# A change to a kernel

A Trainium2 kernel in raw Bass. Each change is traced through the code before it is run; then its result is given, and at the end why.

## The inputs

From the reference program:

~~~python
D_MODEL = 1024
BATCH = 1
SEQ = 256
DEPTH = 1
N_MEM = 256
EPS = 1e-6
GLA_HEADS = 4
GLA_DK = D_MODEL // (2 * GLA_HEADS)
GLA_DV = D_MODEL // GLA_HEADS
GLA_RANK = 16
GLA_GATE_NORM = 16.0
GLA_CHUNK = 64
DSA_HEADS = 8
DSA_KV_HEADS = 2
DSA_HD = D_MODEL // DSA_HEADS
IDX_HEADS = 8
IDX_DIM = 64
TOPK_MAX = 256
Q_BLOCK = 128
REL_BUCKETS = 32
REL_MAX_DIST = 128
X_HEADS = 4
X_HD = D_MODEL // X_HEADS
N_BRANCH = 3
SPLIT_SIZES = (
    GLA_HEADS * GLA_DK,
    GLA_HEADS * GLA_DK,
    GLA_HEADS * GLA_DV,
    GLA_RANK,
    GLA_HEADS * GLA_DV,
    DSA_HEADS * DSA_HD,
    DSA_KV_HEADS * DSA_HD,
    DSA_KV_HEADS * DSA_HD,
    IDX_HEADS * IDX_DIM,
    IDX_DIM,
    IDX_HEADS,
    DSA_HEADS * DSA_HD,
    X_HEADS * X_HD,
    X_HEADS * X_HD,
    N_BRANCH * D_MODEL,
)
W_IN_COLS = 11352
NORM_EPS = 1e-6
GDN_HEADS = 4
GDN_HEAD_DIM = 128
GDN_WIDTH = GDN_HEADS * GDN_HEAD_DIM
GDN_CONV = 4
GDN_CHUNK = 64
NSA_HEADS = 8
NSA_KV_GROUPS = 2
NSA_HEAD_DIM = 64
def setup_inputs(seed=0):
    out = dict(first_inputs(seed))
    for name, value in second_inputs(seed + 1).items():
        if name != "x":
            out[name + "_2"] = value
    return out
def setup_inputs(seed=0):
    import zlib
    import numpy as np
    out = dict(_drawn_inputs(seed))
    spreads = {}
    factors = {'g_mem': 8.0,
     'mix_norm_gain_2': 6.759,
     'gdn_out_norm_gain_2': 8.0,
     'cmp_pos_k_2': 64.0,
     'cmp_pos_v_2': 64.0,
     'ffn_norm_gain_2': 16.561,
     'b_gla_a': 4.151,
     'g_gla': 3.576}
    for name, (base, spread) in spreads.items():
        noise = np.random.default_rng([zlib.crc32(name.encode()), seed]).standard_normal(out[name].shape)
        drawn = base * np.exp(spread * noise) if base else spread * noise
        out[name] = jnp.asarray(drawn.astype(out[name].dtype))
    for name, factor in factors.items():
        out[name] = (out[name] * factor).astype(out[name].dtype)
    return out
~~~

## The kernel

This version passes the check below. Parts that the changes do not touch are left out, as marked.

~~~python
import itertools
import math
from contextlib import ExitStack
import numpy as np
import concourse.bass as bass
from concourse import mybir
D = 1024
S = 256
KT = D // 128
TT = S // 128
H1, DK, DV, RANK = 4, 128, 256, 16
CH = 64
# ... lines 13 to 27 left out
EPS = 1e-6
NSLOT = 5
NHI = 3
SBUF = 53200
SPLIT = (NSLOT + NHI) * 2048 + 2 * KT * S
# ... lines 33 to 35 left out
    at = 0
# ... lines 37 to 46 left out
    def put(name, value, rows=128):
        at, width = CONST[name]
# ... lines 49 to 100 left out
def build(nc, A, consts, out):
    F = mybir.dt.float32
# ... lines 103 to 106 left out
    mm = nc.tensor.matmul
    act = nc.scalar.activation
    stt = nc.vector.scalar_tensor_tensor
    tsc = nc.vector.tensor_scalar
    tt_ = nc.vector.tensor_tensor
    ctx = ExitStack()
    with ctx:
        signals = {}
        def signal(name):
            if name not in signals:
                signals[name] = ctx.enter_context(nc.semaphore(name))
            return signals[name]
        R = mybir.dt.float32r
        def rounded(name, at, shape):
            with ExitStack() as over:
                if at:
                    over.enter_context(nc.sbuf_tensor(f"under_{name}", [128, at], F))
                return over.enter_context(nc.sbuf_tensor(name, shape, R))
        HI_AT = NSLOT * 2048
        H_AT = HI_AT + NHI * 2048
        w_lo = rounded("w_lo", 0, [128, NSLOT, 2048])
        w_hi = rounded("w_hi", HI_AT, [128, NHI, 2048])
        h_both = rounded("h_both", H_AT, [128, 2, KT, S])
        h_hi, h_lo = h_both[:, 0, :, :], h_both[:, 1, :, :]
# ... lines 131 to 165 left out
        cv_at, ns_at, v_tok_at, z2_at = region(12 * S), region(8 * S), region(TT * S), region(4 * S)
        mb_at, egc_at = region(TT * D), region(4 * S)
        nA_at, qkT_at = region(1024), region(1024)
        oT_lo_at = region(1024)
        Tm_at, TmT_at, zst_at = region(1024), region(1024), region(1024)
        nAm_at = (region(1024), region(1024))
        kcT_at, vcn_at, w2v_at = region(16), region(128), region(64)
# ... lines 173 to 178 stand in the diff
        oT_lo = rounded("oT_lo", SPLIT + oT_lo_at, [128, 4, S])
        m2_hi, m2_lo = (rounded(n, SPLIT + at, [128, KT, S]) for n, at in (("m2_hi", nA_at), ("m2_lo", ns_at)))
        f_hi, f_lo = (rounded(n, SPLIT + at, [128, FT, S]) for n, at in (("f_hi", second_at), ("f_lo", second_at + FT * S)))
        g_fin_at = second_at + 2 * FT * S
        f_spare_at = g_fin_at + D
        f_scale_at = f_spare_at + 1024
        assert f_scale_at + 512 <= ARENA
        ring = ctx.enter_context(nc.sbuf_tensor("ring", [128, NSLOT, 2048], F))
        ctx.enter_context(nc.sbuf_tensor("under_arena", [128, SPLIT - HI_AT], F))
# ... lines 188 to 194 left out
        x_mid = nc.dram_tensor("x_mid_rows", (TT, 128, D), F, kind="Internal").ap()
        def flat(off, n, rows=128):
            assert off + n <= ARENA
            return arena[0:rows, off:off + n]
        def tiled(off, a, b):
            return flat(off, a * b).rearrange("p (a b) -> p a b", a=a)
        def const(name):
            a, w = CONST[name]
            if a < CONST["bucket"][0]:
                return flat(kept_at + a, w)
            if a < CONST["lev"][0]:
                return flat(first_at + a - CONST["bucket"][0], w)
            return flat(second_at + a - CONST["lev"][0], w)
        ident = const("ident")
        diag3 = const("diag3")
        xres, xn = tiled(xres_at, TT, D), tiled(xn_at, TT, D)
        stat = flat(stat_at, 128)
        mhalf = flat(half_at, 1)
        par = flat(par_at, 160)
        gain = {"x": par[:, 0:8], "m": par[:, 8:16], "y": par[:, 16:24], "f": par[:, 24:32]}
# ... lines 215 to 221 left out
        sumsq, rstd, neg_max, p_sum, p_inv, var = (stat[:, 16 * i:16 * i + 16] for i in range(6))
# ... lines 223 to 256 left out
        ma, mb = xn, tiled(mb_at, TT, D)
# ... lines 258 to 277 left out
        kcT, vcn = flat(kcT_at, 16), flat(vcn_at, 128, 16)
        w2k, w2v = flat(w2k_at, 64), flat(w2v_at, 64)
        pc = tiled(second_at + CONST["cos"][0] - CONST["lev"][0], TT, 128)
        g_fin = flat(g_fin_at, D)
        gate_sum = [flat(probT_at + 256 * i, 256) for i in range(4)]
# ... lines 283 to 288 stand in the diff
            return v[:, k0:k1 if k1 is not None else v.shape[1], :]
        def piece(w, c0, n, at=0, k0=0, k1=None):
            v = rows_of(w, k0, k1)
            return (v[:, :, c0:c0 + n], v.shape[1], at)
# ... lines 293 to 304 left out
        for half in range(2):
# ... lines 306 to 351 left out
        def unit_size(name):
            if name.startswith("bn"):
                return 2048
            pieces, width = units[name]
            return pieces[0][1] * width
# ... lines 357 to 360 left out
        order = []
        splits = []
        unit_used = {}
        loaded = {}
        splits_by = {}
        def full(name):
            n = turns[name]
            return bank_full[n % 8], n // 8 + 1
        def read(name):
            n = turns[name]
            return bank_read[n % 8], n // 8 + 1
        def bank_of(name):
            return banks[turns[name] % 8]
# ... lines 374 to 386 left out
        def _(pe):
            loads = [0] * NSLOT
            def open_bank(name, wait=True):
                n = len(turns)
                turns[name] = n
                if n >= 8 and wait:
                    pe.wait_ge(bank_read[n % 8], n // 8)
                return banks[n % 8]
            def done(name, ins):
                ins.then_inc(full(name)[0], 1)
                splits_by[name] = len(splits)
            parts = [0]
            def part_done(name, ins):
                ins.then_inc(signal("part_done"), 1)
                parts[0] += 1
                unit_used[name] = (signal("part_done"), parts[0])
# ... lines 403 to 412 left out
            def split_unit(name, width):
                i = load_here(name)
                splits.append(name)
                pe.wait_ge(signal("w_split"), len(splits))
                m = unit_size(name)
                return tuple(w.rearrange("p (k c) -> p k c", c=width)
                             for w in (w_hi[:, (len(splits) - 1) % NHI, 0:m], w_lo[:, i, 0:m]))
            def three(o, stationary, moving, start, stop):
                (ah, al), (bh, bl) = stationary, moving
                mm(o, ah, bh, start=start, stop=False, skip_group_check=True)
                mm(o, ah, bl, start=False, stop=False, skip_group_check=True)
                return mm(o, al, bh, start=False, stop=stop, skip_group_check=True)
            h_parts, m_parts = (h_hi, h_lo), (m_hi, m_lo)
            def project_channels(name, x):
                wh, wl = split_unit(name, 256)
# ... lines 428 to 435 left out
            def project_channels_aside(name, both, high):
                wh, wl = split_unit(name, 256)
                for bank_name in (name, name + "x"):
                    open_bank(bank_name)
                for c, bank_name in enumerate((name, name + "x")):
                    s, o = slice(128 * c, 128 * c + 128), bank_of(bank_name)
                    for i in range(KT):
                        mm(o[:, :], wh[:, i, s], both[:, :, i, :], start=i == 0, stop=False, skip_group_check=True)
                        ins = mm(o[:, 0:256], wl[:, i, s], high[:, i, :], start=False, stop=i == KT - 1,
                                 skip_group_check=True)
                    done(bank_name, ins)
                unit_used[name] = full(name + "x")
            def project_channels_by_parts(name, x):
                bank = open_bank(name)
                for part, k0 in (("a", 0), ("b", 4)):
                    wh, wl = split_unit(name + part, 256)
# ... lines 452 to 460 left out
            def project_tokens(name, x):
                wh, wl = split_unit(name, 256)
# ... lines 463 to 470 left out
            def tokens_part(title, unit_name, x, k0, k1, last, tag=None, pair_ready=None, between=None):
                wh, wl = split_unit(unit_name, 512)
                for t in range(TT):
                    s = slice(128 * t, 128 * t + 128)
                    o = bank_of(f"{title}{t}")[:, :]
                    for k in range(k0, k1):
                        if tag is not None and t == 0:
                            pe.wait_ge(*read(f"T{tag}{k // 2}"))
                        if pair_ready is not None and t == 0 and k % 2 == 0:
                            pe.wait_ge(signal(pair_ready), k // 2 + 1)
                        ins = three(o, (x[0][:, k, s], x[1][:, k, s]), (wh[:, k - k0, :], wl[:, k - k0, :]),
                                    k == 0, k == last)
                    if k1 - 1 == last:
                        done(f"{title}{t}", ins)
                        unit_used[unit_name] = full(f"{title}{t}")
                    elif t == TT - 1:
                        part_done(unit_name, ins)
                    if between is not None and t == 0:
                        between()
            def rows_projection(name, x, tag, last_rows, between=None):
# ... lines 491 to 495 left out
                tokens_part(f"{name}1", f"{name}1a", x, 0, 4, KT - 1)
                tokens_part(f"{name}0", f"{name}0b", x, 4, 8, KT - 1, tag)
                tokens_part(f"{name}1", f"{name}1b", x, 4, 8, KT - 1, between=between)
            def wide_tokens(title, x, between=None, tag=None):
                for t in range(TT):
                    open_bank(f"{title}{t}")
                tokens_part(title, title + "a", x, 0, 4, KT - 1, tag)
# ... lines 503 to 515 stand in the diff
                for _ in range(n):
                    mm(bank[:, :], tile, tile.unsqueeze(1).broadcast_to([128, 4, 128]), start=True, stop=True)
            def transpose_tokens(tag, src, fill=0):
                for j in range(4):
                    bank = open_bank(f"T{tag}{j}")
                    if j == 0:
                        identity_products(bank, fill)
                for t in range(TT):
                    pe.wait_ge(signal(f"scaled_{tag}"), t + 1)
                    for j in range(4):
                        for kk in range(2):
                            k = 2 * j + kk
                            ins = nc.tensor.transpose(bank_of(f"T{tag}{j}")[:, 256 * kk + 128 * t:256 * kk + 128 * t + 128],
                                                      src[:, t, 128 * k:128 * k + 128], ident)
                        if t == TT - 1:
                            done(f"T{tag}{j}", ins)
            bank = open_bank("par0")
            pe.wait_ge(signal("zeros"), 1)
            identity_products(bank, 3, zeros)
            pe.wait_ge(signal("ident_in"), 16)
            pe.wait_ge(signal("params0"), 16 * 6)
            done("par0", nc.tensor.transpose(bank[:, 0:38], par_rows[0][0:38, :], ident[0:38, 0:38]))
# ... lines 538 to 544 stand in the diff
            bank = open_bank("ik2")
            mm(bank[0:64, 0:256], ident[64:128, 64:128], smallT[64:128, :], start=True, stop=True)
            for t in range(TT):
                ins = nc.tensor.transpose(bank[:, 256 + 8 * t:264 + 8 * t], iwT[:, 128 * t:128 * t + 128],
                                          ident[32:40, 32:40])
# ... lines 550 to 726 left out
            for s, (kind, b, c) in enumerate(merge_slots):
# ... lines 728 to 731 left out
                def between():
# ... lines 733 to 735 left out
                        branch_ready(1, 4)
                    if s == 11:
                        transpose_wide("1", merged, (0, 1))
                wide_tokens(f"{kind}{b}{c}", h_parts if kind == "sg" else (y_hi[b], y_lo[b]), between)
# ... lines 740 to 749 stand in the diff
            bank = open_bank("gtok")
            for t in range(TT):
                ins = nc.tensor.transpose(bank[:, 56 * t:56 * t + 56], gateT[:, 128 * t:128 * t + 128], ident[0:56, 0:56])
            done("gtok", ins)
            project_channels("c1", h_parts)
            project_channels("c2", h_parts)
            pe.wait_ge(signal("consts2"), 16)
# ... lines 757 to 808 left out
            pe.wait_ge(signal("squares"), 4)
# ... lines 810 to 877 left out
            def nsa_logits(p):
# ... lines 879 to 881 left out
                for a, e, q0, k1 in ((0, 128, 0, 128), (128, 384, 128, 256)):
                    for g in range(2):
                        i, half = 2 * p + g, slice(64 * g, 64 * g + 64)
# ... lines 885 to 891 left out
            def nsa_out(r):
                bank = open_bank(f"no{r}")
                outs = [bank[64 * g:64 * g + 64, 0:256] for g in range(2)]
                for b in range(2):
                    for q in range(2):
                        for g in range(2):
# ... lines 898 to 901 left out
                            mm(outs[g][:, 128 * q:256], v_tok[:, q, v0:v0 + 64],
                               nprobT[i % 4][:, 256 * q:256 + 128 * q], start=b == 0 and q == 0, stop=False,
                               skip_group_check=True)
# ... lines 905 to 914 left out
            def gdn_chunk(c):
                t, r = c // 2, 64 * (c % 2)
                if c > 0:
                    pe.wait_ge(*read(f"gs{c - 1}"))
                    pe.wait_ge(*read("wt1"))
                    bank = open_bank(f"ws{c}")
                    for h in range(4):
                        ins = mm(bank[r:r + 64, 128 * h:128 * h + 128], wT[:, 8 * (c % 2) + 4 * t + h, :],
                                 gstate[c - 1][:, 128 * h:128 * h + 128], start=True, stop=True)
                    done(f"ws{c}", ins)
# ... lines 925 to 1018 left out
            def gdn_out():
# ... lines 1020 to 1022 left out
                for t in range(TT):
                    bank = open_bank(f"gd{t}")
                    for h, c in itertools.product(range(4), range(2)):
                        r = slice(64 * c, 64 * c + 64)
                        mm(bank[r, 128 * h:128 * h + 128], qkT[r, 4 * t + h, :], v_new[r, 4 * t + h, :],
                           start=h == 0, stop=False, skip_group_check=True)
                for t in range(TT):
                    for h in range(4):
                        for c in (2 * t, 2 * t + 1):
                            if c > 0:
                                r = 64 * (c % 2)
                                ins = mm(bank_of(f"gd{t}")[r:r + 64, 128 * h:128 * h + 128], egc[:, h, 64 * c:64 * c + 64],
# ... lines 1035 to 1048 stand in the diff
                tokens_part(f"{name}{c}", f"{name}{c}", x, 0, 4, 3, None, pair_ready, between)
            pe.wait_ge(*read("no3"))
            def gdn_transposes():
                pe.wait_ge(*read("gd1"))
# ... lines 1053 to 1087 left out
            def gate_up_part(j, half):
                name, k0 = f"gu{j}{half}", 0 if half == "a" else 4
                wh, wl = split_unit(name, 512)
                for k in range(k0, k0 + 4):
                    if j == 0:
                        pe.wait_ge(*read(f"Tf{k // 2}"))
                    for c in (0, 2, 3, 1):
# ... lines 1095 to 1098 left out
                        ins = mm(o[:, 0:256], wl[:, k - k0, w], h_hi[:, k, :], start=False, stop=k == KT - 1,
                                 skip_group_check=True)
# ... lines 1101 to 1132 left out
        def _(sp):
# ... lines 1134 to 1136 left out
            for i, name in enumerate(order):
# ... lines 1138 to 1151 left out
                else:
                    dst = ring[:, s, 0:unit_size(name)].rearrange("p (k c) -> p k c", c=width)
# ... lines 1154 to 1185 left out
                if name == "sg11b":
                    sp.wait_ge(*full("do3"))
                    sp.dma_start(g_post, A["g_post"].broadcast_to([128, D])).then_inc(signal("g_post_in"), 16)
                if name == "wo1b":
                    sp.wait_ge(*unit_used["bo11b"])
                    sp.dma_start(xres, A["x"][0].rearrange("(t p) d -> p t d", p=128)).then_inc(signal("x_again"), 16)
                    sp.dma_start(flat(second_at, NCONST - CONST["lev"][0]), consts[:, CONST["lev"][0]:NCONST])\
                      .then_inc(signal("consts2"), 16)
                if name == "c2":
                    sp.wait_ge(signal("x_mid"), 4)
                    sp.dma_start(x_mid.rearrange("t p d -> p t d"), xres).then_inc(signal("x_mid_out"), 16)
                if name == "w2o0a":
                    sp.wait_ge(*full("no3"))
                    sp.dma_start(xres, x_mid.rearrange("t p d -> p t d")).then_inc(signal("x_mid_back"), 16)
# ... lines 1200 to 1210 left out
            def step(ins):
                count[0] += 1
                ins.then_inc(signal(name), 1)
                eng.wait_ge(signal(name), count[0])
# ... lines 1215 to 1226 left out
        def _(sc):
# ... lines 1228 to 1234 left out
            def squares(tag, src, col, t, wait):
                sc.wait_ge(*wait)
                act(probT[:, 0:2, :].rearrange("p a b -> p (a b)"), src[:, t, :], ACT.Square,
                    accum_out=sumsq[:, col + t:col + t + 1]).then_inc(signal(f"sumsq_{tag}"), 1)
                sc.wait_ge(signal(f"sumsq_{tag}"), t + 1)
            square_count = {}
            def half_squares(tag, src, col, c, t):
                n = square_count[tag] = square_count.get(tag, 0) + 1
                i = col + 2 * c + t
                act(probT[:, c, :], src, ACT.Square, accum_out=sumsq[:, i:i + 1]).then_inc(signal(f"sumsq_{tag}"), 1)
                sc.wait_ge(signal(f"sumsq_{tag}"), n)
            high_count = [0]
            def highs(n):
                while high_count[0] < min(n, len(splits)):
                    k = high_count[0]
                    name = splits[k]
                    m = unit_size(name)
# ... lines 1252 to 1258 stand in the diff
                highs(splits_by[name] + 2)
                sc.wait_ge(*full(name))
            def bank_reader(name):
                return bank_read[turns[name] % 8]
            def copy(name, dst, src=None, scale=None, inc=None):
                bank_ready(name)
                src = bank_of(name)[:, :] if src is None else src
                act(dst, src, ACT.Copy, scale=1.0 if scale is None else scale).then_inc(inc or bank_reader(name), 1)
            def high_of_transposed(tag, hi, columns=range(4)):
                for j in columns:
                    sc.wait_ge(*full(f"T{tag}{j}"))
                    for kk in range(2):
                        k = 2 * j + kk
                        ins = act(hi[:, k, :], bank_of(f"T{tag}{j}")[:, 256 * kk:256 * kk + 256], ACT.Copy,
                                  scale=gain[tag][:, k:k + 1])
                    ins.then_inc(signal(f"high_{tag}"), 1)
# ... lines 1275 to 1281 left out
            def tanh(user, src, bank=None, wait=None, inc=None, n=512):
# ... lines 1283 to 1290 left out
                act(tnh[:, i % 2, 0:n], src, ACT.Tanh, scale=0.5).then_inc(inc or signal("tanh_done"), 1)
# ... lines 1292 to 1304 left out
            act(ikT[0], bank_of("ik2")[0:64, 0:256], ACT.Copy).then_inc(signal("ik2"), 1)
# ... lines 1306 to 1308 left out
            for i, name in enumerate(("is00", "is01", "is10", "is11", "is12", "is13")):
# ... lines 1310 to 1312 left out
                act(relu[:, i % 2, :], bank_of(name)[:, :], ACT.Relu).then_inc(bank_reader(name), 1)
# ... lines 1314 to 1392 left out
            def branch_high(b, j, src):
                act(pair(y_hi[b], j), pair(src, j), ACT.Copy).then_inc(signal(f"y{b}_high"), 1)
# ... lines 1395 to 1408 left out
            def high_of_rows(tag, hi, columns):
                for j in columns:
                    bank_ready(f"T{tag}{j}")
                    act(pair(hi, j), bank_of(f"T{tag}{j}")[:, :], ACT.Copy, scale=0.5).then_inc(signal(f"high_{tag}"), 1)
            highs(splits_by["zd3"] + 3)
            for s, (kind, b, c) in enumerate(merge_slots):
# ... lines 1415 to 1423 left out
                if 1 <= s <= DH:
                    i = s - 1
                    if i >= 3:
                        sc.wait_ge(*full(f"do{(i - 3) // 2}"))
                    sc.wait_ge(*full(f"dp{i}"))
                    act(probT[:, i % 3, 0:384], bank_of(f"dp{i}")[:, 0:384], ACT.Copy).then_inc(bank_reader(f"dp{i}"), 1)
# ... lines 1430 to 1436 left out
                    high_of_rows("1", mg_hi, (2, 3))
            for c in range(2):
                for t in range(TT):
                    if (c, t) == (0, 1):
# ... lines 1441 to 1453 stand in the diff
            for j in range(6):
                copy(f"c{j}", raw[:, 2 * j:2 * j + 2, 3:S + 3], bank_of(f"c{j}")[:, :].rearrange("p (a b) -> p a b", a=2))
                if j == 0:
                    bank_ready("gtok")
                    act(tok.rearrange("p a b -> p (a b)"), bank_of("gtok")[:, 0:112], ACT.Tanh, scale=0.5)\
# ... lines 1459 to 1463 left out
                if j == 2:
# ... lines 1465 to 1468 left out
                    act(cols[:, :, 8:12], gc[:, :, 4:8], ACT.Exp).then_inc(bank_reader("gc"), 1)
# ... lines 1470 to 1475 left out
            def square_of(j):
                sc.wait_ge(signal("silu_done"), j + 1)
                act(pair(sq, j), pair(cv, j), ACT.Square).then_inc(signal("squares"), 1)
# ... lines 1479 to 1486 left out
            act(nA, nA, ACT.Exp, scale=-1.0).then_inc(signal("d_exp"), 1)
# ... lines 1488 to 1493 left out
            def hidden_tanh():
# ... lines 1495 to 1497 left out
                act(pc[:, :, 0:30], hb, ACT.Tanh, scale=0.5).then_inc(signal("hid_tanh"), 1)
# ... lines 1499 to 1507 left out
            def level_copy(n):
                for t in range(TT):
                    copy(f"lz{n}{t}", zst[:, 4 * t:4 * t + 4, :].rearrange("p a b -> p (a b)"), bank_of(f"lz{n}{t}")[:, 0:256])
                if n > 1:
                    for t in range(TT):
# ... lines 1513 to 1523 stand in the diff
                    sc.wait_ge(*full(f"no{(i - 4) // 4}"))
                copy(f"np{i}", nprobT[i % 4], bank_of(f"np{i}")[:, 0:384])
            def compressed_copies():
                sc.wait_ge(signal("x_mid_out"), 16)
# ... lines 1528 to 1562 left out
            for t in range(TT):
                if t == 0:
                    sc.wait_ge(*full("xt51"))
                copy(f"u{t}", u_tok[:, 4 * t:4 * t + 4, :].rearrange("p a b -> p (a b)"))
# ... lines 1567 to 1574 stand in the diff
                for h in range(4):
                    ins = act(tnh[:, 0, 0:128], bank_of(f"gd{t}")[:, 128 * h:128 * h + 128], ACT.Square,
                              scale=a_cols[:, t, h:h + 1], accum_out=sumsq[:, 8 + 4 * t + h:9 + 4 * t + h])
                    if 4 * t + h < 7:
# ... lines 1579 to 1582 left out
            for j in range(2):
                sc.wait_ge(*read(f"gt{j}"))
                act(pair(z2_hi, j), pair(z2, j), ACT.Copy).then_inc(signal("z2_high"), 1)
# ... lines 1586 to 1593 left out
            def ffn_high(j):
                sc.wait_ge(signal("gated"), j + 1)
                act(pair(f_hi, j), prob[:, j % 2, :], ACT.Copy).then_inc(signal("f_high"), 1)
            def low_tokens(name, dst, j):
# ... lines 1598 to 1600 left out
                act(dst, bank_of(name)[:, 256:512], ACT.Copy).then_inc(signal("low_tokens"), 1)
# ... lines 1602 to 1616 left out
        def _(gp):
            step = stepper(gp, "pool_step")
            step(gp.memset(mhalf, -0.5))
            def rsqrt_mean(tag, col, n, width, count=1):
                gp.wait_ge(signal(f"sumsq_{tag}"), count)
                step(nc.gpsimd.tensor_scalar(var[:, col:col + n], sumsq[:, col:col + n], 1 / width, EPS, ALU.mult, ALU.add))
                nc.gpsimd.tensor_tensor(rstd[:, col:col + n], var[:, col:col + n], mhalf.broadcast_to([128, n]), ALU.pow)\
                    .then_inc(signal(f"rstd_{tag}"), 1)
            def rsqrt_first(tag, col, t, n):
                gp.wait_ge(signal(f"sumsq_{tag}"), n)
                step(nc.gpsimd.tensor_scalar(var[:, col + t:col + t + 1], sumsq[:, col + t:col + t + 1], 1 / D, EPS,
                                             ALU.mult, ALU.add))
            def rsqrt_second(tag, col, t, n):
                i = slice(col + 2 + t, col + 3 + t)
                gp.wait_ge(signal(f"sumsq_{tag}"), n)
                step(nc.gpsimd.tensor_scalar(var[:, i], sumsq[:, i], 1 / D, var[:, col + t:col + t + 1], ALU.mult, ALU.add))
                nc.gpsimd.tensor_tensor(rstd[:, i], var[:, i], mhalf, ALU.pow).then_inc(signal(f"rstd_{tag}"), 1)
# ... lines 1634 to 1637 left out
            gp.wait_ge(signal("relu_used"), 6)
            gp.memset(attT, 0.0).then_inc(signal("att_zero"), 1)
            for h in range(H1):
                rsqrt_mean("g", 8 + 2 * h, 2, DV, h + 1)
            def bias_and_pen(h):
                if h == 0:
                    gp.wait_ge(signal("toep_in"), 16 * DH)
                    gp.wait_ge(signal("pen_ready"), 1)
                if h >= 2:
                    gp.wait_ge(*read(f"dl{h - 2}"))
                nc.gpsimd.tensor_tensor(bias_pen[:, h % 2, 0:128], toep[:, h, 128:256], pen[:, 0:128], ALU.add)
                nc.gpsimd.tensor_tensor(bias_pen[:, h % 2, 128:384], toep[:, h, :], pen[:, 128:384], ALU.add)\
                    .then_inc(signal("bias_pen"), 1)
            for h in range(DH):
                bias_and_pen(h)
            rsqrt_first("wo", 4, 0, 1)
# ... lines 1654 to 1662 stand in the diff
            nc.gpsimd.memset(raw[:, :, 0:3], 0.0).then_inc(signal("conv_pad"), 1)
            gp.wait_ge(signal("egc"), 2)
            gp.wait_ge(signal("decay2"), 1)
            gp.wait_ge(signal("silu_done"), 2)
            nc.gpsimd.tensor_tensor(egc, egc, cv[:, 0:4, :], ALU.mult).then_inc(signal("q_decayed"), 1)
            gp.wait_ge(*read("ss"))
            nc.gpsimd.tensor_tensor(norm_cols, norm_cols, mhalf.broadcast_to([128, 16]), ALU.pow)\
                .then_inc(signal("norm_cols"), 1)
            def rope_cos(name, a, n):
                gp.wait_ge(*full(name))
# ... lines 1673 to 1677 left out
            def level_mask(n):
                if n >= 2:
                    gp.wait_ge(*full(f"lz{n - 2}1" if n > 2 else "t01"))
                    gp.wait_ge(signal("T_start"), 1)
                m = const("lev")[:, CH * n:CH * n + CH].unsqueeze(1).broadcast_to([128, 8, CH])
                nc.gpsimd.tensor_tensor(nAm[n % 2], nA, m, ALU.mult).then_inc(signal("level_mask"), 1)
            gp.wait_ge(signal("nA_ready"), 1)
# ... lines 1685 to 1687 left out
            gp.wait_ge(*read("qg1"))
# ... lines 1689 to 1699 left out
        def _(ve):
# ... lines 1701 to 1705 left out
            def reader(name):
                return bank_read[turns[name] % 8]
            low_count = [0]
            def lows(n):
# ... lines 1710 to 1718 stand in the diff
                lows(splits_by[name] + 2)
                ve.wait_ge(*full(name))
            def low_of_pair(b, j, src):
                ve.wait_ge(signal(f"y{b}_high"), j + 1)
                tt_(pair(y_lo[b], j), pair(src, j), pair(y_hi[b], j).bitcast(F), ALU.subtract)\
                    .then_inc(signal(f"y{b}_split"), 1)
            def low_of_rows(tag, lo, hi, columns):
                for j in columns:
                    ve.wait_ge(signal(f"high_{tag}"), j + 1)
                    stt(pair(lo, j), bank_of(f"T{tag}{j}")[:, :], 0.5, pair(hi, j).bitcast(F), ALU.mult, ALU.subtract)\
                        .then_inc(reader(f"T{tag}{j}"), 1)
            def rstd_of(tag, col, t):
                ve.wait_ge(signal(f"rstd_{tag}"), t + 1)
                return rstd[:, col + t:col + t + 1]
            def scale_tile(tag, dst, src, col, t):
                r = rstd_of(tag, col, t)
                tsc(dst[:, t, :], src[:, t, :], r, None, ALU.mult).then_inc(signal(f"scaled_{tag}"), 1)
# ... lines 1736 to 1738 left out
            def low_of_transposed(tag, lo, hi, columns=range(4)):
                for j in columns:
                    ve.wait_ge(signal(f"high_{tag}"), j + 1)
                    for kk in range(2):
                        k = 2 * j + kk
                        ins = stt(lo[:, k, :], bank_of(f"T{tag}{j}")[:, 256 * kk:256 * kk + 256], gain[tag][:, k:k + 1],
                                  hi[:, k, :].bitcast(F), ALU.mult, ALU.subtract)
                    ins.then_inc(reader(f"T{tag}{j}"), 1)
            def twice_silu(name, dst):
# ... lines 1748 to 1751 left out
                stt(dst, tnh[:, i % 2, :], 1.0, bank_of(name)[:, :], ALU.add, ALU.mult).then_inc(reader(name), 1)
            nc.vector.memset(zeros, 0.0).then_inc(signal("zeros"), 1)
            scale_tile("x", xn, xres, 0, 0)
            ve.wait_ge(*full("par0"))
# ... lines 1756 to 1915 left out
            def causal_scores(pre, i, scale, add):
                name = f"{pre}l{i}"
                bank_ready(name)
                rows, slots = causal_rows[pre]
# ... lines 1920 to 1926 left out
            def sparse_gate(j):
                ve.wait_ge(*full(f"do{j}"))
                stt(pair(zd, j), bank_of(f"do{j}")[:, :], 0.5, pair(zd, j), ALU.mult, ALU.mult).then_inc(reader(f"do{j}"), 1)
# ... lines 1930 to 1944 left out
            def merge(b, c):
                for t in range(TT):
                    name = f"bo{b}{c}{t}"
                    whole = merged[:, t, 512 * c:512 * c + 512]
                    dst = whole if b == 0 else relu[:, t, :]
                    ve.wait_ge(*full(name))
# ... lines 1951 to 1981 left out
            def wo_gain(c, t):
                s = slice(512 * c, 512 * c + 512)
                ve.wait_ge(signal("sumsq_wo"), 2 * c + t + 1)
                tt_(xn[:, t, s], bank_of(f"wo{c}{t}")[:, :], g_post[:, s], ALU.mult).then_inc(reader(f"wo{c}{t}"), 1)
            def x_in_the_middle(t):
                r = rstd_of("wo", 6, t)
                for c in range(2):
                    s = slice(512 * c, 512 * c + 512)
# ... lines 1990 to 2008 stand in the diff
                tt_(alpha, bank_of("gtok")[:, 0:112].rearrange("p (t c) -> p t c", t=TT)[:, :, 4:8],
                    dt_bias.unsqueeze(1).broadcast_to([128, TT, 4]), ALU.add).then_inc(reader("gtok"), 1)
                tsc(cols[:, :, 0:4], tok[:, :, 0:4], 0.5, 0.5, ALU.mult, ALU.add)
                step(tsc(gate_tok, tok[:, :, 32:56], 0.5, 0.5, ALU.mult, ALU.add))
                ve.wait_ge(signal("alpha_ln"), 1)
                step(tsc(alpha, alpha, 0.0, None, ALU.max))
# ... lines 2015 to 2017 left out
            def decays():
# ... lines 2019 to 2033 left out
                tsc(nA, nA, 0.0, None, ALU.max).then_inc(signal("d_min"), 1)
            def silu_of(j):
# ... lines 2036 to 2038 left out
                stt(pair(cv, j), tnh[:, i % 2, :], 1.0, pair(cv, j), ALU.add, ALU.mult).then_inc(signal("silu_done"), 1)
            ve.wait_ge(signal("conv_pad"), 1)
            ve.wait_ge(signal("consts2"), 16)
# ... lines 2042 to 2122 left out
            for kv in range(2):
                bank_ready(f"sh{kv}")
                for g in range(2):
                    for q in range(2):
                        r = slice(64 * q, 64 * q + 64)
                        t_ = bank_of(f"sh{kv}")[r, 256 * g:256 * g + 256].rearrange("p (n s) -> p s n", s=16)
                        dst = cblk[kv][r, :, 15 * g:15 * g + 15]
# ... lines 2130 to 2253 left out
            def nsa_branch(c, t):
                title = f"bn{c}{t}"
# ... lines 2256 to 2270 left out
            def gdn_branch(c, t):
                title = f"bg{c}{t}"
# ... lines 2273 to 2290 left out
            def add_residual(c, t):
                title = f"w2o{c}{t}"
# ... lines 2293 to 2371 left out
~~~

## The check

Each version is built for the chip and then run in the instruction-level simulator with its race detector on. The run must end, and the outputs must be finite and agree with the reference within bounds. A version can fail by a data race, a semaphore race, a deadlock, NaN or inf, wrong values, a read of memory that it has not written, or a refusal by the build. The simulator fills memory that was never written with NaN and refuses most reads of bytes that still belong to an earlier tile.

## Change 1, to the kernel above

~~~diff
--- before.py
+++ after.py
@@ -173,6 +173,7 @@
         for at in (xq_at, mk_at, mv_at, zg_at, zd_at, zx_at, gq_at, gv_at, raw_at, oT_lo_at, nAm_at[0], z2_at, nA_at, ns_at,
                    second_at, second_at + FT * S):
             assert at % 128 == 0
+        r_hi, r_lo = (rounded(n, SPLIT + at, [128, KT, S]) for n, at in (("r_hi", cv_at), ("r_lo", nA_at)))
         z2_hi = rounded("z2_hi", SPLIT + nAm_at[0], [128, 4, S])
         z2_lo = rounded("z2_lo", SPLIT + z2_at, [128, 4, S])
         oT_hi = rounded("oT_hi", SPLIT + raw_at + 2048, [128, 4, S])
@@ -283,6 +284,8 @@
         up_sum = [flat(f_spare_at + 256 * i, 256) for i in range(4)]
         gate_pair, up_pair = (tiled(at, 2, 512) for at in (probT_at, f_spare_at))
         scale_diag, scale_row = tiled(f_scale_at, TT, 128), flat(f_scale_at + 256, S)
+        scaled_rows = tiled(Tm_at, KT, S)
+        y_diag, y_row = tiled(zst_at, TT, 128), flat(zst_at + 256, S)
         w1, w2 = A["w_in"][0], A["w_in_2"][0]
         def rows_of(w, k0=0, k1=None):
             v = w.rearrange("(k p) c -> p k c", p=128)
@@ -503,13 +506,13 @@
                 if between is not None:
                     between()
                 tokens_part(title, title + "b", x, 4, 8, KT - 1, tag)
-            def high_parts_first(o, wh, wl, tag):
+            def high_parts_first(o, wh, wl, tag, low_ready):
                 for i in range(KT):
                     pe.wait_ge(signal(f"high_{tag}"), i // 2 + 1)
                     mm(o, wh[:, i, :], h_hi[:, i, :], start=i == 0, stop=False, skip_group_check=True)
                     mm(o, wl[:, i, :], h_hi[:, i, :], start=False, stop=False, skip_group_check=True)
                 for i in range(KT):
-                    pe.wait_ge(*read(f"T{tag}{i // 2}"))
+                    pe.wait_ge(*low_ready(i // 2))
                     ins = mm(o, wh[:, i, :], h_lo[:, i, :], start=False, stop=i == KT - 1, skip_group_check=True)
                 return ins
             def identity_products(bank, n, tile=ident):
@@ -538,7 +541,7 @@
             transpose_tokens("x", xn)
             wh, wl = split_unit("small", 128)
             bank = open_bank("small")
-            done("small", high_parts_first(bank[:, 0:256], wh, wl, "x"))
+            done("small", high_parts_first(bank[:, 0:256], wh, wl, "x", lambda j: read(f"Tx{j}")))
             unit_used["small"] = full("small")
             project_channels_by_parts("iq0", h_parts)
             pe.wait_ge(*read("small"))
@@ -740,10 +743,51 @@
                 if 2 <= s <= DH and s % 2 == 0:
                     sparse_out(s // 2 - 1)
             rows_projection("wo", (mg_hi, mg_lo), "1", lambda: transpose_wide("1", merged, (2, 3)))
-            transpose_tokens("y", xn, 4)
+            def transpose_middle(t):
+                for c in range(2):
+                    bank = open_bank(f"Ty{2 * t + c}")
+                    pe.wait_ge(signal("x_mid"), 2 * t + c + 1)
+                    for kk in range(4):
+                        k = 4 * c + kk
+                        ins = nc.tensor.transpose(bank[:, 128 * kk:128 * kk + 128], xres[:, t, 128 * k:128 * k + 128], ident)
+                    done(f"Ty{2 * t + c}", ins)
+            def middle_scales():
+                pe.wait_ge(signal("consts2"), 16)
+                pe.wait_ge(signal("y_diag"), 1)
+                bank = open_bank("yb")
+                done("yb", mm(bank[:, 0:256], const("ones").broadcast_to([128, 128]),
+                              y_diag.rearrange("p a b -> p (a b)"), start=True, stop=True))
+            def first_gate():
+                transpose_middle(0)
+                o = [open_bank(f"ma0{t}")[:, :] for t in range(TT)]
+                weights = []
+                for half in range(2):
+                    weights.append(split_unit(f"ma0{'ab'[half]}", 512))
+                    for k in range(4 * half, 4 * half + 4):
+                        wh, wl = (w[:, k % 4, :] for w in weights[half])
+                        pe.wait_ge(signal("high_raw"), k + 1)
+                        mm(o[0], r_hi[:, k, 0:128], wh, start=k == 0, stop=False, skip_group_check=True)
+                        mm(o[0], r_hi[:, k, 0:128], wl, start=False, stop=False, skip_group_check=True)
+                transpose_middle(1)
+                for k in range(KT):
+                    pe.wait_ge(signal("low_raw"), k + 1)
+                    ins = mm(o[0], r_lo[:, k, 0:128], weights[k // 4][0][:, k % 4, :], start=False, stop=k == KT - 1,
+                             skip_group_check=True)
+                done("ma00", ins)
+                for k in range(KT):
+                    if k == 4:
+                        part_done("ma0a", ins)
+                        middle_scales()
+                    pe.wait_ge(signal("low_raw"), KT + k + 1)
+                    ins = three(o[1], (r_hi[:, k, 128:256], r_lo[:, k, 128:256]),
+                                [w[:, k % 4, :] for w in weights[k // 4]], k == 0, k == KT - 1)
+                done("ma01", ins)
+                unit_used["ma0b"] = full("ma01")
+            first_gate()
+            wide_tokens("ma1", (r_hi, r_lo))
             wh, wl = split_unit("beta", 56)
             bank = open_bank("ba")
-            done("ba", high_parts_first(bank[0:56, 0:256], wh, wl, "y"))
+            done("ba", high_parts_first(bank[0:56, 0:256], wh, wl, "y", lambda j: (signal("split_y"), j + 1)))
             unit_used["beta"] = full("ba")
             project_channels("c0", h_parts)
             pe.wait_ge(*read("ba"))
@@ -1035,14 +1079,19 @@
                                          gstate[c - 1][:, 128 * h:128 * h + 128], start=False, stop=True,
                                          skip_group_check=True)
                     done(f"gd{t}", ins)
+            def gate_part(name, half, between=None):
+                if half == 0:
+                    for t in range(TT):
+                        open_bank(f"{name}{t}")
+                tokens_part(name, f"{name}{'ab'[half]}", h_parts, 4 * half, 4 * half + 4, KT - 1, between=between)
             gdn_state(0)
-            wide_tokens("ma0", h_parts, lambda: gdn_chunk(1))
+            gate_part("mb0", 0, lambda: gdn_chunk(1))
             gdn_state(1)
-            wide_tokens("ma1", h_parts, lambda: gdn_chunk(2))
+            gate_part("mb0", 1, lambda: gdn_chunk(2))
             gdn_state(2)
-            wide_tokens("mb0", h_parts, lambda: gdn_chunk(3))
+            gate_part("mb1", 0, lambda: gdn_chunk(3))
             gdn_out()
-            wide_tokens("mb1", h_parts)
+            gate_part("mb1", 1)
             def merge_part(name, c, x, pair_ready=None, between=None):
                 for t in range(TT):
                     open_bank(f"{name}{c}{t}")
@@ -1252,7 +1301,12 @@
                     sc.wait_ge(*loaded[name])
                     if k >= NHI:
                         sc.wait_ge(*unit_used[splits[k - NHI]])
-                    act(w_hi[:, k % NHI, 0:m], ring[:, order.index(name) % NSLOT, 0:m], ACT.Copy)\
+                    at = 0
+                    if name == "ma0b":
+                        at = m // 2
+                        act(w_hi[:, k % NHI, 0:at], ring[:, order.index(name) % NSLOT, 0:at], ACT.Copy)\
+                            .then_inc(signal("w_high_first"), 1)
+                    act(w_hi[:, k % NHI, at:m], ring[:, order.index(name) % NSLOT, at:m], ACT.Copy)\
                         .then_inc(signal("w_high"), 1)
                     high_count[0] += 1
             def bank_ready(name):
@@ -1441,13 +1495,39 @@
                         highs(splits_by["wo01"] + 3)
                     bank_ready(f"wo{c}{t}")
                     half_squares("wo", bank_of(f"wo{c}{t}")[:, :], 4, c, t)
-            squares("y", xres, 2, 0, (signal("x_mid"), 2))
-            square_count["y"] = 1
-            for c in range(2):
-                sc.wait_ge(signal("x_mid"), c + 3)
-                half_squares("y", xres[:, 1, 512 * c:512 * c + 512], 0, c, 1)
-            high_of_transposed("y", h_hi)
+            def high_of_middle(t):
+                for c in range(2):
+                    sc.wait_ge(*full(f"Ty{2 * t + c}"))
+                    for kk in range(4):
+                        k = 4 * c + kk
+                        act(r_hi[:, k, 128 * t:128 * t + 128], bank_of(f"Ty{2 * t + c}")[:, 128 * kk:128 * kk + 128], ACT.Copy,
+                            scale=gain["y"][:, k:k + 1]).then_inc(signal("high_raw"), 1)
+            def middle_gate(name, t):
+                sc.wait_ge(*full(f"{name}{t}"))
+                c = int(name[2])
+                act(ma[:, t, 512 * c:512 * c + 512], bank_of(f"{name}{t}")[:, :], ACT.Tanh, scale=rstd[:, 2 + t:3 + t])\
+                    .then_inc(bank_reader(f"{name}{t}"), 1)
+            high_of_middle(0)
+            for t in range(TT):
+                squares("y", xres, 2, t, (signal("x_mid"), 2 * t + 2))
+            high_of_middle(1)
+            highs(splits_by["ma00"] + 1)
+            for t in range(TT):
+                sc.wait_ge(signal("rstd_y"), t + 1)
+            middle_gate("ma0", 0)
+            sc.wait_ge(*full("yb"))
+            act(y_row, bank_of("yb")[:, 0:256], ACT.Copy).then_inc(bank_reader("yb"), 1)
+            highs(splits_by["ma00"] + 2)
+            middle_gate("ma0", 1)
+            for j in range(4):
+                sc.wait_ge(*read(f"Ty{2 + j // 2}"))
+                for k in (2 * j, 2 * j + 1):
+                    ins = act(h_hi[:, k, :], scaled_rows[:, k, :], ACT.Copy, scale=gain["y"][:, k:k + 1])
+                ins.then_inc(signal("high_y"), 1)
             step(act(a_pos, a_log, ACT.Exp))
+            highs(splits_by["ma10"] + 2)
+            for t in range(TT):
+                middle_gate("ma1", t)
             copy("ba", gateT, bank_of("ba")[0:56, 0:256])
             def conv_tanh(j):
                 tanh(f"conv{j}", pair(cv, j), wait=(signal("conv_done"), j + 1))
@@ -1513,11 +1593,11 @@
                         copy(f"tm{n}{t}", Tm[:, 4 * t:4 * t + 4, :].rearrange("p a b -> p (a b)"),
                              bank_of(f"tm{n}{t}")[:, 0:256])
             def merge_gate(name):
-                dst, c = (ma, mb)[name[1] == "b"], int(name[2])
+                c = int(name[2])
                 for t in range(TT):
                     title = f"{name}{t}"
                     bank_ready(title)
-                    act(dst[:, t, 512 * c:512 * c + 512], bank_of(title)[:, :], ACT.Tanh, scale=0.5)\
+                    act(mb[:, t, 512 * c:512 * c + 512], bank_of(title)[:, :], ACT.Tanh, scale=0.5)\
                         .then_inc(bank_reader(title), 1)
             def nsa_copy(i):
                 if i >= 4:
@@ -1567,8 +1647,6 @@
             for c in range(2):
                 copy(f"wt{c}", wT[:, 8 * c:8 * c + 8, :].rearrange("p a b -> p (a b)"))
             nsa_step(15)
-            merge_gate("ma0")
-            merge_gate("ma1")
             merge_gate("mb0")
             for t in range(TT):
                 bank_ready(f"gd{t}")
@@ -1654,9 +1732,11 @@
             rsqrt_first("wo", 4, 1, 2)
             rsqrt_second("wo", 4, 0, 3)
             rsqrt_second("wo", 4, 1, 4)
-            rsqrt_mean("y", 2, 1, D, 1)
-            rsqrt_first("y", 0, 1, 2)
-            rsqrt_second("y", 0, 1, 3)
+            for t in range(TT):
+                i = slice(2 + t, 3 + t)
+                gp.wait_ge(signal("sumsq_y"), t + 1)
+                step(nc.gpsimd.tensor_scalar(var[:, i], sumsq[:, i], 4 / D, 4 * EPS, ALU.mult, ALU.add))
+                nc.gpsimd.tensor_tensor(rstd[:, i], var[:, i], mhalf, ALU.pow).then_inc(signal("rstd_y"), 1)
             gp.wait_ge(signal("consts2"), 16)
             gp.dma_start(w2k, A["cmp_w2_k_2"][0]).then_inc(signal("w2_in"), 16)
             gp.dma_start(w2v, A["cmp_w2_v_2"][0]).then_inc(signal("w2_in"), 16)
@@ -1710,9 +1790,13 @@
                 while low_count[0] < min(n, len(splits)):
                     k = low_count[0]
                     name = splits[k]
-                    i, m = order.index(name) % NSLOT, unit_size(name)
+                    i, m, at = order.index(name) % NSLOT, unit_size(name), 0
+                    if name == "ma0b":
+                        at = m // 2
+                        ve.wait_ge(signal("w_high_first"), 1)
+                        tt_(w_lo[:, i, 0:at], ring[:, i, 0:at], w_hi[:, k % NHI, 0:at].bitcast(F), ALU.subtract)
                     ve.wait_ge(signal("w_high"), k + 1)
-                    tt_(w_lo[:, i, 0:m], ring[:, i, 0:m], w_hi[:, k % NHI, 0:m].bitcast(F), ALU.subtract)\
+                    tt_(w_lo[:, i, at:m], ring[:, i, at:m], w_hi[:, k % NHI, at:m].bitcast(F), ALU.subtract)\
                         .then_inc(signal("w_split"), 1)
                     low_count[0] += 1
             def bank_ready(name):
@@ -1990,19 +2074,44 @@
                     ve.wait_ge(*read(f"wo{c}{t}"))
                     stt(xres[:, t, s], xn[:, t, s], r, xres[:, t, s], ALU.mult, ALU.add).then_inc(signal("x_mid"), 1)
             ve.wait_ge(signal("g_post_in"), 16)
-            for t in range(TT):
-                bank_ready(f"wo0{t}")
-                wo_gain(0, t)
-            lows(splits_by["wo11"] + 2)
+            bank_ready("wo00")
+            wo_gain(0, 0)
+            lows(splits_by["wo01"] + 3)
+            ve.wait_ge(*full("wo01"))
+            wo_gain(0, 1)
             ve.wait_ge(signal("x_again"), 16)
             wo_gain(1, 0)
             x_in_the_middle(0)
             wo_gain(1, 1)
             x_in_the_middle(1)
-            ve.wait_ge(signal("x_mid"), 4)
-            scale_tile("y", xn, xres, 2, 0)
-            scale_tile("y", xn, xres, 2, 1)
-            low_of_transposed("y", h_lo, h_hi)
+            def low_of_middle(t):
+                for k in range(KT):
+                    s, at = slice(128 * t, 128 * t + 128), 128 * (k % 4)
+                    ve.wait_ge(signal("high_raw"), KT * t + 4 * (k // 4) + 4)
+                    stt(r_lo[:, k, s], bank_of(f"Ty{2 * t + k // 4}")[:, at:at + 128], gain["y"][:, k:k + 1],
+                        r_hi[:, k, s].bitcast(F), ALU.mult, ALU.subtract).then_inc(signal("low_raw"), 1)
+            def scale_middle(t, c):
+                title, s = f"Ty{2 * t + c}", slice(128 * t, 128 * t + 128)
+                rows = bank_of(title)[:, :].rearrange("p (k c) -> p k c", k=4)
+                tt_(scaled_rows[:, 4 * c:4 * c + 4, s], rows, y_row[:, s].unsqueeze(1).broadcast_to([128, 4, 128]), ALU.mult)\
+                    .then_inc(reader(title), 1)
+            low_of_middle(0)
+            low_of_middle(1)
+            for t in range(TT):
+                ins = tsc(y_diag[:, t, :], ident, rstd_of("y", 2, t), 2.0, ALU.mult, ALU.mult)
+            ins.then_inc(signal("y_diag"), 1)
+            lows(splits_by["ma00"] + 1)
+            ve.wait_ge(*read("yb"))
+            for c in range(2):
+                for t in range(TT):
+                    scale_middle(t, c)
+            lows(splits_by["ma00"] + 2)
+            for j in range(4):
+                ve.wait_ge(signal("high_y"), j + 1)
+                for k in (2 * j, 2 * j + 1):
+                    ins = stt(h_lo[:, k, :], scaled_rows[:, k, :], gain["y"][:, k:k + 1], h_hi[:, k, :].bitcast(F),
+                              ALU.mult, ALU.subtract)
+                ins.then_inc(signal("split_y"), 1)
             def gates():
                 bank_ready("gtok")
                 ve.wait_ge(signal("tok_tanh"), 1)
~~~

### Trace

1. Hunks, in order.
   - `r_hi` goes at `cv_at` and `r_lo` at `nA_at`, both `[128, 8, 256]` float32r.
   - `scaled_rows` goes on `Tm_at`. `y_diag` and `y_row` go on `zst_at`.
   - `high_parts_first` takes `low_ready`. "small" passes `read(f"Tx{j}")`.
   - PE: `transpose_tokens("y", xn, 4)` is replaced by `first_gate()` and `wide_tokens("ma1", ...)`. New banks are Ty0..3 in another layout and `yb`. New semaphores are `high_raw`, `low_raw`, `y_diag`, `split_y`.
   - PE late: `gate_part` runs mb0 and mb1 in halves around the GDN chunks.
   - ACT: the high of `ma0b` is split in two with `w_high_first`. The y norm is rewritten, and the ma gates are moved and written into `xn`.
   - Pool: rstd y is computed with factor 4, columns 2 and 3.
   - DVE: the low of `ma0b` is split. `low_of_middle`, `scale_middle` and the `split_y` loop are added.

2. Space. `r_hi` needs 2048 words, and `region(12 * S)` gives 3072. `r_lo` needs 2048, and `nA_at, qkT_at` are two neighbouring regions of 1024, the span `m2_hi` already takes. `scaled_rows` needs 2048 over `Tm_at, TmT_at`. `y_diag` plus `y_row` take 512 of zst's 1024. `cv_at` is not in the 128 assertion, but `ns_at` is and follows it by 3072 = 24 * 128, so if `region` hands out neighbours `cv_at` is aligned too.

3. Do the transposes read finished rows? `transpose_middle(t)` waits for `x_mid` 2t+c+1. `x_in_the_middle(t)` increments once per c in that order, so Ty2 waits for 3 and Ty3 for 4. Each transpose puts 128 columns at 128*kk, four per 512-word bank. xres is saved by SP only after `x_mid` 4, and `compressed_copies` on ACT follows ACT's own waits on all Ty banks.

4. Bank conflict between ACT and DVE on Ty? `high_of_middle(0)` makes `high_raw` 1..4 from Ty0 and 5..8 from Ty1. `low_of_middle` at k=0..3 waits for 0+0+4 = 4, at k=4 for 8, and for t=1, k=7 for 8+4+4 = 16. DVE enters a bank only when ACT's four reads of it have completed. `scale_middle` reads much later, behind `read("yb")`, which ACT gives after all its highs.

5. The ma00 sum. For k=0..7 it takes r_hi*wh and r_hi*wl, then r_lo*wh, with start only at k=0 and stop at the last. `weights[k // 4][0]` is the high part. Row tile 0 waits for `high_raw` k+1 and `low_raw` k+1. Row tile 1 waits for `low_raw` 8+k+1, which implies its high. The two tiles use two banks, so no start flag clears another group's bits.

6. Weight splits. Let J be the count after wo1b. Then ma0a is index J, ma0b J+1, ma1a J+2, ma1b J+3, beta J+4, c0 J+5. wo00 and wo01 finish with wo0b, so `splits_by` is J-1.
   - ACT `highs(splits_by["wo01"] + 3)` reaches J+2, covering ma0b. DVE `lows(... + 3)` reaches the same. ma0b's high waits for wo0b, which PE finishes by itself.
   - `splits_by["ma00"]` is J+2. ACT and DVE at +1 cover ma1a, whose high waits for wo1b. At +2 they cover ma1b, whose high waits for ma0a, given by `part_done` after k=3 of tile 1.
   - Halves of ma0b: DVE waits for `w_high_first` 1, then `w_high`. The ring slot is overwritten in place half by half, and ACT's second read is of the other half. `w_high` still rises once per unit.

7. Is there a cycle around `yb`? PE at k=4 waits for `y_diag`. DVE gives it after both `low_of_middle` and rstd_y 1 and 2. Pool needs `sumsq_y` 1 and 2, which ACT makes from x_mid 2 and 4. ACT then waits for full ma00, already issued by PE before. ACT copies yb, DVE scales, and PE needs only `w_split` for ma1. No wait points backwards.

8. Bank turns: Ty0=n, Ty1, ma00, ma01, Ty2, Ty3, yb, ma10=n+7, ma11=n+8. ma11 needs Ty0 read, which `scale_middle(0, 0)` gives without needing ma1. Each of these banks gets exactly one read increment: Ty by `scale_middle`, yb by the copy, ma by `middle_gate`.

9. Arithmetic. Pool computes (4/D*sum + 4*EPS)^-0.5 = rstd/2, just the 0.5 that Tanh needs, applied per token partition. `y_diag` multiplies by 2.0, so ones times the diagonal gives true rstd along tokens on all partitions. `scale_middle` has one PSUM input and one SBUF input, which is legal. `const("ones")` is read after `consts2` 16.

10. `scaled_rows` readers: j=0,1 wait for Ty2. DVE's order is Ty0, Ty2, Ty1, Ty3, so k=0..3 have both tiles. j=2,3 wait for Ty3. `split_y` is incremented per pair, and beta's low pass waits for j+1.

11. Further splits. ACT `highs(splits_by["ma10"] + 2)` reaches beta and c0: beta waits for full ma01, c0 for ma1a. DVE's `lows` first makes beta's low, then c0's, so PE goes on.

12. Reuse of the new places. cv is written by DVE only after c0 copies, and c0 follows ma11 on PE, so `r_hi` is spent. The writers of nA and Tm come after gtok by the printed order. `ma` is written after x_mid 4, when DVE has finished with `xn`. One question stays: wo_gain(1, 1) reads `g_post` while ACT may already write `r_hi`. Where `g_post` lies is left out, as is anything that borrows `xn` later.

13. Late gates. Let L be the splits before mb0a. Opens run mb00, mb01, ws1, gs1, ws2, gs2, mb10, mb11, ws3, gd0, gd1 as far as printed. mb00 is done before ws2, and ws3 (eight on) needs its read, which ACT gives before gd0. DVE at ws1 needs w_high L+3, and ACT's `bank_ready("mb00")` issues it before any wait on mb0a. At ws2, L+4 needs mb0a used, and `part_done` at t=1 precedes it. At ws3, L+5 comes from ACT's `bank_ready("gd0")` ahead of its wait on gd0. Bank mb10+8 comes before the gt banks; the place of ACT's mb1 gate is left out.

14. Weighing. No printed line leaves a wait unmet or a read unordered. The riskiest new access is DVE and ACT sharing the Ty banks, closed by `ve.wait_ge(signal("high_raw"), KT * t + 4 * (k // 4) + 4)`. The remaining risk is a race through hidden aliasing of `cv_at` with `g_post`, then a hidden bank wait. The forecast is a pass.

Verdict before the run: it passes the check (chance of passing: 72 in 100).

### Result

The version passed the check. It also gave the right result on a Trainium2 chip.

## Why change 1 passed

A near version failed with a data race:

~~~text
PsumBankConflict: PSUM bank conflict (core 0): DVE READ(bank3) and the earlier Activation READ(bank3) both use PSUM bank 3, partitions 0-31, and nothing orders them: the earlier instruction is Activation instruction #252 and engine DVE is only synchronized with Activation instructions through #249.
Prior Instruction I-6895 : ACT Activation out=[dt.float32r@r_hi_set+768:[[2048, 128], [1, 128]]] in=[dt.float32@bank3_set+384:[[512, 128], [1, 128]], 0, dt.float32@arena_set+9243:[[32720, 128], [1, 1]], 0] func=ActivationFunctionType.Copy  update:S[high_raw]++1
[cut]
~~~

From that version to this one:

~~~diff
--- before.py
+++ after.py
@@ -2088,5 +2088,5 @@
                 for k in range(KT):
                     s, at = slice(128 * t, 128 * t + 128), 128 * (k % 4)
-                    ve.wait_ge(signal("high_raw"), KT * t + k + 1)
+                    ve.wait_ge(signal("high_raw"), KT * t + 4 * (k // 4) + 4)
                     stt(r_lo[:, k, s], bank_of(f"Ty{2 * t + k // 4}")[:, at:at + 128], gain["y"][:, k:k + 1],
                         r_hi[:, k, s].bitcast(F), ALU.mult, ALU.subtract).then_inc(signal("low_raw"), 1)
~~~

The easiest place to break was PSUM sharing: Activation reads a Ty bank for `r_hi` while the DVE reads the same bank for `r_lo`. `high_of_middle` makes four reads per bank, each adding one to `high_raw`, and `low_of_middle` has no other wait on Activation. The line `ve.wait_ge(signal("high_raw"), KT * t + 4 * (k // 4) + 4)` asks for 4, 8, 12 or 16, so the DVE enters a bank only after its fourth Activation read.

The near version waited for `KT * t + k + 1`. That covered the data dependence, since `r_hi` block k was written, but at t=0, k=0 the value 1 left three Activation reads of the bank open. The message names the Activation side: #252 writes `r_hi_set+768` (block 3 of 256) from `bank3_set+384`, the fourth block of 128 in the bank. The DVE was synchronized only through #249, three earlier, which fits the first increment. The DVE side is given only as a read of bank3; it is likely the k=0 `stt`.

The deciding rule comes from the message and the PSUM page of the Trainium skill: two engines may not touch one bank and quadrant at once, reads against reads and disjoint columns included. The skill page reports an error and wrong data on trn2 for such pairs. The near version on a chip: not run.

The trace in hindsight. The forecast was right. Step 4 decided it: it worked out the waits 4, 8 and 16 and treated read against read as a conflict, the exact fault of the near version. No conclusion that the verdict rests on is false. One clause of step 7 is too narrow: "PE needs only `w_split` for ma1" leaves out that opening ma11 waits for the read of Ty0, which step 8 supplies. The recounts hold: ma11 is eight turns after Ty0, `splits_by["ma00"]` is J+2, and `sc.wait_ge` for ma1b's high falls on ma0a.

Step 12 left open where `g_post` lies and who borrows `xn` later, and step 13 left open ACT's mb1 gate; both rested on left-out lines. The pass settles them for the simulator's race and deadlock checks, and the chip run gave right values. Step 2's alignment of `cv_at` assumed neighbouring regions; the accepted build is consistent with it.

To carry over. When a change lets two engines read one PSUM bank block by block, check that the second engine waits for the first one's last access to that bank, not merely for the block it consumes.
